# A change to a kernel

A Trainium2 kernel in Tile. Each change is traced through the code before it is run; then its result is given, and at the end why.

## The inputs

From the reference program:

~~~python
D_MODEL = 1024
BATCH = 1
SEQ = 128
DEPTH = 2
DEC_BATCH = 1
DEC_SEQ = 1024
PAST_LEN = 128
GRID_W = 64
N_MIXERS = 2
N_A = (DEPTH + 1) // 2
N_B = DEPTH // 2
HG_HEADS = 8
HG_DK = D_MODEL // HG_HEADS
HG_DV = D_MODEL // HG_HEADS
SCAN_CHUNK = 64
MIX_CHUNK = 128
ROWS_PER_CHUNK = MIX_CHUNK // GRID_W
CM_GROUPS = 8
CM_GROUP_W = D_MODEL // CM_GROUPS
D_FF = 4 * D_MODEL
N_MOD = 6
EPS = 1e-6
kernel_name = "hybrid_hgrn2_chunkmlp_diffusion_step"
_first_inputs = setup_inputs
_narrow_inputs = setup_inputs
~~~

The reference program's inputs, by name, type and shape:

~~~text
x_prompt: float32 [1, 128, 1024]
x_sample: float32 [1, 1024, 1024]
state_hgrn: float32 [1, 1, 2, 8, 128, 128]
c: float32 [1, 1024]
c_ctx: float32 [1024]
ada_w: float32 [2, 1024, 6144]
ada_b: float32 [2, 6144]
norm_mix_g: float32 [2, 1024]
norm_mlp_g: float32 [2, 1024]
mlp_w1: float32 [2, 1024, 4096]
mlp_w2: float32 [2, 4096, 1024]
hgrn_w_in: float32 [1, 1024, 5120]
hgrn_lb_logits: float32 [2, 2, 1024]
hgrn_onorm_g: float32 [1, 8, 128]
hgrn_w_out: float32 [1, 1024, 1024]
cm_w_in: float32 [1, 1024, 2048]
cm_ln_g: float32 [1, 1024]
cm_ln_b: float32 [1, 1024]
cm_w_s: float32 [1, 8, 128, 128]
cm_b_s: float32 [1, 8, 128]
cm_w_out: float32 [1, 1024, 1024]
final_norm_g: float32 [1024]
~~~

## The kernel

This version passes the check below.

~~~python
from contextlib import ExitStack
import concourse.bass as bass
import concourse.tile as tile
from concourse import mybir
from concourse._compat import with_exitstack
F32 = mybir.dt.float32
F32R = mybir.dt.float32r
U8 = mybir.dt.uint8
AF = mybir.ActivationFunctionType
ALU = mybir.AluOpType
PSUM = bass.MemoryType.PSUM
EPS = 1e-6
T = 1152
NC = 9
TB = 384
NTB = 3
KD = 8
V_NORM_MIX = 0
V_NORM_MLP = 16
V_FINAL = 32
V_LN_G = 40
V_LN_B = 48
V_ONORM = 56
V_LOGIT = 64
V_COND = 96
V_ADA_B = 112
V_COLS = 208
def cut(t, off, dims):
    a = t[:]
    return bass.AP(a.tensor, a.offset + off, [list(a.ap[0])] + [list(d) for d in dims])
@with_exitstack
def kernel_body(
    ctx: ExitStack,
    tc: tile.TileContext,
    xT: bass.AP,
    vecs: bass.AP,
    state: bass.AP,
    ada_w: bass.AP,
    w_in: bass.AP,
    w_out: bass.AP,
    w1: bass.AP,
    w2: bass.AP,
    cw_u: bass.AP,
    cw_v: bass.AP,
    cw_out: bass.AP,
    w_s: bass.AP,
    b_s: bass.AP,
    ident: bass.AP,
    sel: bass.AP,
    masks: bass.AP,
    yT: bass.AP,
    new_state: bass.AP,
):
    nc = tc.nc
    const = ctx.enter_context(tc.tile_pool(name="const", bufs=1))
    big = ctx.enter_context(tc.tile_pool(name="big", bufs=1))
    wpool = ctx.enter_context(tc.tile_pool(name="wpool", bufs=2))
    scr = ctx.enter_context(tc.tile_pool(name="scr", bufs=4))
    psum = ctx.enter_context(tc.tile_pool(name="psum", bufs=4, space=PSUM))
    vec_sb = const.tile([128, V_COLS], F32, name="vec_sb")
    nc.sync.dma_start(out=vec_sb, in_=vecs)
    id_sb = const.tile([128, 128], F32, name="id_sb")
    sel_sb = const.tile([128, 2], F32, name="sel_sb")
    mask_sb = const.tile([128, 7, 128], U8, name="mask_sb")
    ones_d = const.tile([128, 128], F32, name="ones_d")
    ones_h = const.tile([128, 128], F32, name="ones_h")
    eps_sb = const.tile([128, 1], F32, name="eps_sb")
    sc32 = const.tile([128, KD, 32], F32, name="sc32")
    sgc = const.tile([128, KD, 2], F32, name="sgc")
    mod = const.tile([128, 2, 48, 2], F32, name="mod")
    amod = const.tile([128, 4, KD, 2], F32, name="amod")
    lb = const.tile([128, 16], F32, name="lb")
    oml = const.tile([128, 16], F32, name="oml")
    lbm = const.tile([128, 16], F32, name="lbm")
    nc.vector.memset(ones_d, 1.0 / 1024.0)
    nc.vector.memset(ones_h, 1.0 / 128.0)
    nc.vector.memset(eps_sb, EPS)
    nc.vector.memset(sc32, 0.0)
    conds = vec_sb[:, V_COND:V_COND + 16].rearrange("p (k c) -> p k c", c=2)
    nc.scalar.activation(sgc, conds, AF.Sigmoid)
    nc.vector.tensor_tensor(out=sc32[:, :, 0:2], in0=conds, in1=sgc, op=ALU.mult)
    xtiles = {}
    def alloc_x():
        for k in range(KD):
            t = big.tile([128, T], F32, tag="X", name=f"x{k}", bufs=KD)
            xtiles[k] = t
    def ptile(name):
        return big.tile([128, TB], F32R, tag="P", name=name, bufs=48)
    def stile(name, n=TB):
        return scr.tile([128, n], F32, tag="s", name=name)
    def zps(name):
        return psum.tile([128, TB], F32, tag="z", name=name)
    def gps(name):
        return psum.tile([128, TB], F32, tag="g", name=name, bufs=3)
    def ranges(j):
        return [(0, 128, 0), (128, TB, 1)] if j == 0 else [(0, TB, 1)]
    def tbs(j):
        return slice(j * TB, (j + 1) * TB)
    specs = []
    for h in range(8):
        for sect in (3, 0, 1, 2, 4) if h == 0 else (4, 3, 0, 1, 2):
            specs.append((w_in[sect * 8 + h], [KD, 128], nc.gpsimd))
    for part in range(2):
        for p in range(4):
            specs.append((w_out[part, p], [2, 4, 128], nc.vector if part == 0 else nc.gpsimd))
    def mlp_specs(l):
        for b in range(8):
            for n in range(4):
                specs.append((w1[l, 4 * b + n], [KD, 128], nc.gpsimd if b == 0 else nc.vector))
            for p in range(4):
                specs.append((w2[l, b, p], [2, 4, 128], nc.gpsimd if b == 7 else nc.vector))
    mlp_specs(0)
    for half in range(2):
        for kp in range(4):
            specs.append((cw_v[half, kp], [2, 512], nc.gpsimd if half == 0 else nc.vector))
    for g in range(8):
        specs.append((cw_u[g], [KD, 128], nc.vector))
    for n in range(8):
        specs.append((cw_out[n], [KD, 128], nc.vector if n < 4 else nc.gpsimd))
    mlp_specs(1)
    wextra = []
    wrot = [0]
    raws = {}
    whl = {}
    wstate = {"load": 0, "split": 0, "use": 0}
    def w_load():
        i = wstate["load"]
        if i >= len(specs):
            return
        src, shape, _ = specs[i]
        raw = wpool.tile([128] + shape, F32, tag="raw", name="wraw", bufs=2)
        nc.sync.dma_start(out=raw, in_=src)
        raws[i] = raw
        wstate["load"] += 1
    def w_split():
        i = wstate["split"]
        if i >= len(specs):
            return
        if wstate["load"] <= i:
            w_load()
        _, shape, eng = specs[i]
        if wextra:
            wrot[0] = (wrot[0] + 1) % 5
            pool, sfx = (wextra[0], "x") if wrot[0] < 3 else (wpool, "")
        else:
            pool, sfx = wpool, ""
        raw = raws.pop(i)
        hi = pool.tile([128] + shape, F32R, tag="wh" + sfx, name="whi")
        lo = pool.tile([128] + shape, F32R, tag="wl" + sfx, name="wlo")
        nc.scalar.activation(hi, raw, AF.Copy)
        eng.tensor_tensor(out=lo, in0=raw, in1=hi.bitcast(F32), op=ALU.subtract)
        whl[i] = (hi, lo)
        wstate["split"] += 1
        w_load()
    def w_next():
        i = wstate["use"]
        wstate["use"] += 1
        while wstate["split"] <= i:
            w_split()
        return whl.pop(i)
    def w_ahead(depth=None):
        d = depth if depth is not None else (4 if wextra else 1)
        n = 0
        while wstate["split"] < wstate["use"] + d and n < 2:
            w_split()
            n += 1
    def mm3(ps, wh, wl, act, n):
        for k in range(n):
            ah, al = act(k)
            nc.tensor.matmul(ps, wh(k), ah, start=(k == 0), stop=False)
            nc.tensor.matmul(ps, wh(k), al, start=False, stop=False)
            nc.tensor.matmul(ps, wl(k), ah, start=False, stop=(k == n - 1))
    def mm_k(ps, w, act):
        mm3(ps, lambda k: w[0][:, k, :], lambda k: w[1][:, k, :], act, KD)
    def mm_p(ps, w, n2, act):
        mm3(ps, lambda k: w[0][:, n2, k, :], lambda k: w[1][:, n2, k, :], act, 4)
    def split(dst_h, dst_l, src, eng):
        nc.scalar.activation(dst_h, src, AF.Copy)
        eng.tensor_tensor(out=dst_l, in0=src, in1=dst_h.bitcast(F32), op=ALU.subtract)
    def ada_load(l, s, kp):
        raw = wpool.tile([128, 2, 512], F32, tag="raw", name="adar", bufs=2)
        nc.sync.dma_start(out=raw, in_=ada_w[l, s, kp])
        return raw
    def ada_gen(slabs):
        todo = [(l, s, kp) for l, s in slabs for kp in range(4)]
        raw = ada_load(*todo[0])
        ps = None
        for i, (l, s, kp) in enumerate(todo):
            yield
            if kp == 0:
                ps = psum.tile([128, 512], F32, tag="n", name="adaps", bufs=1)
            for k2 in range(2):
                kk = 2 * kp + k2
                g = kk % 4
                nc.tensor.matmul(ps[32 * g:32 * g + 32, :], sc32[:, kk, :], raw[:, k2, :],
                                 start=(kk < 4), stop=(kk >= 4))
            if i + 1 < len(todo):
                raw = ada_load(*todo[i + 1])
            if kp == 3:
                sbs = []
                for hf in range(2):
                    sb = stile("adas", 256)
                    nc.scalar.activation(sb, ps[:, hf * 256:(hf + 1) * 256], AF.Copy)
                    sbs.append(sb)
                yield
                pt = psum.tile([128, 4, 2], F32, tag="n", name="adapt", bufs=1)
                for q in range(4):
                    nc.tensor.matmul(pt[:, q, :], sbs[q // 2][:, (q % 2) * 128:(q % 2 + 1) * 128], sel_sb,
                                     start=True, stop=True)
                c0 = V_ADA_B + 48 * l + 4 * s
                nc.vector.tensor_tensor(out=mod[:, l, 4 * s:4 * s + 4, :], in0=pt,
                                        in1=vec_sb[:, c0:c0 + 4].unsqueeze(2).to_broadcast([128, 4, 2]), op=ALU.add)
    def make_a(i):
        l, sub = divmod(i, 2)
        sc = mod[:, l, 24 * sub + 8:24 * sub + 16, :]
        g0 = (V_NORM_MIX if sub == 0 else V_NORM_MLP) + 8 * l
        g = vec_sb[:, g0:g0 + 8].unsqueeze(2).to_broadcast([128, 8, 2])
        nc.vector.scalar_tensor_tensor(out=amod[:, i], in0=sc, scalar=1.0, in1=g, op0=ALU.add, op1=ALU.mult)
    accs = {}
    def sq_step(j, k):
        xs = xtiles[k][:, tbs(j)]
        if k == 0:
            acc = scr.tile([128, TB], F32, tag="acc", name="acc", bufs=1)
            nc.scalar.activation(acc, xs, AF.Square)
            accs[j] = acc
        else:
            sq = stile("sq")
            nc.scalar.activation(sq, xs, AF.Square)
            nc.gpsimd.tensor_tensor(out=accs[j], in0=accs[j], in1=sq, op=ALU.add)
    rstds = {}
    def rms_fin(j):
        ss = psum.tile([128, TB], F32, tag="n", name="ss", bufs=1)
        nc.tensor.matmul(ss, ones_d, accs.pop(j), start=True, stop=True)
        r = scr.tile([128, TB], F32, tag="rstd", name="rstd", bufs=1)
        nc.scalar.activation(r, ss, AF.Sqrt, bias=eps_sb[:, 0:1])
        nc.vector.reciprocal(r, r)
        rstds[j] = r
    H = {}
    def norm_k(i, j, k):
        l, sub = divmod(i, 2)
        r = rstds[j]
        t = stile("nt")
        hh = ptile("hh")
        hl = ptile("hl")
        for a, b, c in ranges(j):
            sl = slice(j * TB + a, j * TB + b)
            av = amod[:, i, k, c:c + 1]
            bv = mod[:, l, 24 * sub + k, c:c + 1]
            nc.vector.scalar_tensor_tensor(out=t[:, a:b], in0=xtiles[k][:, sl], scalar=av, in1=r[:, a:b],
                                           op0=ALU.mult, op1=ALU.mult)
            nc.scalar.activation(hh[:, a:b], t[:, a:b], AF.Identity, bias=bv)
            nc.vector.scalar_tensor_tensor(out=hl[:, a:b], in0=t[:, a:b], scalar=bv,
                                           in1=hh[:, a:b].bitcast(F32), op0=ALU.add, op1=ALU.subtract)
        H[k, j] = (hh, hl)
    def norm_gen(i, j):
        rms_fin(j)
        yield
        for k in range(KD):
            norm_k(i, j, k)
            yield
    def drain(g):
        for _ in g:
            pass
    def step(g):
        next(g, None)
    def hact(j):
        return lambda k: H[k, j]
    def resid(l, m, n, j, ps):
        for a, b, c in ranges(j):
            xs = xtiles[n][:, j * TB + a:j * TB + b]
            g = mod[:, l, 8 * m + n, c:c + 1]
            nc.vector.scalar_tensor_tensor(out=xs, in0=ps[:, a:b], scalar=g, in1=xs, op0=ALU.mult, op1=ALU.add)
    def idle():
        return iter(())
    def first_groups(body, pend):
        ws = [w_next()]
        for j in range(NTB):
            for i in range(3):
                if j == 0 and i > 0:
                    ws.append(w_next())
                body(i, ws[i], j)
                if j == 2:
                    w_ahead()
                step(pend)
                step(pend)
                if j == 1 and i == 2:
                    drain(pend)
    def tail_groups(bodies, make_norm, per_step):
        pend = idle()
        for j in range(NTB):
            for n, body in enumerate(bodies):
                step(pend)
                body(j)
                for _ in range(per_step if n else per_step - 1):
                    step(pend)
                if j == NTB - 1:
                    w_ahead()
            drain(pend)
            pend = make_norm(j)
        return pend
    with tc.manual_schedule():
        alloc_x()
        for j in range(NTB):
            for k in range(KD):
                nc.sync.dma_start(out=xtiles[k][:, tbs(j)], in_=xT[k, :, tbs(j)])
        nc.sync.dma_start(out=sel_sb, in_=sel)
        ada = ada_gen([(0, 2), (0, 3), (0, 0), (0, 1)])
        for k in range(KD):
            sq_step(0, k)
        for _ in ada:
            pass
        make_a(0)
        w_load()
        w_split()
        nc.sync.dma_start(out=id_sb, in_=ident)
        for lev in range(7):
            mk = stile("mk", 128)
            nc.sync.dma_start(out=mk, in_=masks[:, lev, :])
            nc.vector.tensor_copy(mask_sb[:, lev, :], mk)
        l0 = vec_sb[:, V_LOGIT:V_LOGIT + 16]
        l1 = vec_sb[:, V_LOGIT + 16:V_LOGIT + 32]
        nc.vector.tensor_tensor(out=lbm, in0=l0, in1=l1, op=ALU.max)
        nc.vector.tensor_tensor(out=lb, in0=l0, in1=lbm, op=ALU.subtract)
        nc.vector.tensor_tensor(out=oml, in0=l1, in1=lbm, op=ALU.subtract)
        nc.scalar.activation(lb, lb, AF.Exp)
        nc.scalar.activation(oml, oml, AF.Exp)
        nc.vector.tensor_tensor(out=oml, in0=oml, in1=lb, op=ALU.add)
        nc.vector.reciprocal(lbm, oml)
        nc.vector.tensor_tensor(out=lb, in0=lb, in1=lbm, op=ALU.mult)
        nc.vector.tensor_scalar(out=oml, in0=lb, scalar1=-1.0, scalar2=1.0, op0=ALU.mult, op1=ALU.add)
        drain(norm_gen(0, 0))
        def start_norms():
            for j in (1, 2):
                for k in range(KD):
                    sq_step(j, k)
                yield
                g = norm_gen(0, j)
                for _ in g:
                    yield
        pend0 = start_norms()
        OG = {}
        ogt = {}
        with tc.tile_pool(name="gla", bufs=1, reuse_waits="tile") as gla:
            def z_groups(h):
                st = {}
                def silu(dst):
                    def f(j, ps):
                        s = stile("sig")
                        nc.scalar.activation(s, ps, AF.Sigmoid)
                        nc.vector.tensor_tensor(out=dst[:, tbs(j)], in0=ps, in1=s, op=ALU.mult)
                    return f
                def vtok(vt):
                    def f(j, ps):
                        s = stile("vT")
                        nc.scalar.activation(s, ps, AF.Copy)
                        return lambda: vtr(vt, j, s)
                    return f
                def vtr(vt, j, s):
                    tp = gps("vtp")
                    for c in range(3):
                        nc.tensor.transpose(tp[:, c * 128:(c + 1) * 128], s[:, c * 128:(c + 1) * 128], id_sb)
                    nc.scalar.activation(vt[:, 3 * j:3 * j + 3, :], tp.rearrange("p (c v) -> p c v", v=128), AF.Copy)
                def gate(F, d):
                    def f(j, ps):
                        Fs = F[:, d, tbs(j)]
                        nc.scalar.activation(Fs, ps, AF.Sigmoid)
                        nc.gpsimd.tensor_scalar(out=Fs, in0=Fs, scalar1=oml[:, 8 * d + h:8 * d + h + 1],
                                                scalar2=lb[:, 8 * d + h:8 * d + h + 1], op0=ALU.mult, op1=ALU.add)
                    return f
                evs = {}
                def begin(sect):
                    w = w_next()
                    if sect == 4:
                        og = big.tile([128, T], F32, tag="X", name=f"og{h}", bufs=KD)
                        ogt[h] = og
                        st["og"] = og
                        ev = silu(og)
                    elif sect == 3:
                        st["v"] = gla.tile([128, NC, 128], F32, tag="vtok", name="vtok", bufs=2)
                        ev = vtok(st["v"])
                    elif sect == 0:
                        st["q"] = gla.tile([128, T], F32, tag="q", name="q")
                        ev = silu(st["q"])
                    else:
                        if sect == 1:
                            st["F"] = gla.tile([128, 2, T], F32, tag="F", name="F")
                        ev = gate(st["F"], sect - 1)
                    evs[sect] = (w, ev)
                if h == 0:
                    seq = [(3, 0), (0, 0), (3, 1), (0, 1), (3, 2), (0, 2)]
                    seq += [(sect, j) for sect in (1, 2, 4) for j in range(NTB)]
                else:
                    seq = [(sect, j) for sect in (4, 3, 0, 1, 2) for j in range(NTB)]
                post = None
                for sect, j in seq:
                    if sect not in evs:
                        begin(sect)
                    w, ev = evs[sect]
                    ps = zps("zps")
                    mm_k(ps, w, hact(j))
                    if post:
                        post()
                    post = ev(j, ps)
                    if (j == 0 and h + j + (sect in (1, 2, 4)) > 0) or (h == 0 and sect == 3 and j == 2):
                        w_ahead()
                    yield st
                if post:
                    post()
            order = [(0, 0), (1, 2), (0, 1), (1, 1), (0, 2), (1, 0)]
            def gla_gen(h, st):
                q, F, vt, og = st["q"], st["F"], st["v"], st["og"]
                K = gla.tile([128, 2, T], F32, tag="K", name="K")
                Q = gla.tile([128, 2, T], F32, tag="Q", name="Q")
                A = gla.tile([128, NC, 128], F32, tag="A", name="A")
                TT = gla.tile([128, T + T // 2], F32, tag="TT", name="TT")
                for j in range(NTB):
                    nc.gpsimd.tensor_scalar(out=K[:, :, tbs(j)], in0=F[:, :, tbs(j)], scalar1=-1.0, scalar2=1.0,
                                            op0=ALU.mult, op1=ALU.add)
                ks = gla.tile([128, T], F32, tag="km", name="ks", bufs=2)
                nc.vector.tensor_tensor(out=ks, in0=K[:, 0, :], in1=K[:, 1, :], op=ALU.add)
                nc.vector.tensor_tensor(out=Q[:, 0, :], in0=q, in1=F[:, 1, :], op=ALU.mult)
                nc.vector.tensor_tensor(out=Q[:, 1, :], in0=q, in1=F[:, 0, :], op=ALU.mult)
                def kmix(hh):
                    return cut(K, 0, [[2 * hh, T // (2 * hh)], [T + hh, 2], [1, hh]])
                def kview(km, hh):
                    return km.rearrange("p (b two i) -> p b two i", two=2, i=hh)
                km = gla.tile([128, T], F32, tag="km", name="km", bufs=2)
                nc.scalar.activation(kview(km, 1), kmix(1), AF.Copy)
                yield
                yield
                for j in range(NTB):
                    ps = gps("aps")
                    for c in range(3):
                        t0 = (3 * j + c) * 128
                        nc.tensor.matmul(ps[:, c * 128:(c + 1) * 128], ks[:, t0:t0 + 128], q[:, t0:t0 + 128],
                                         start=True, stop=True)
                    nc.scalar.activation(A[:, 3 * j:3 * j + 3, :], ps.rearrange("p (c t) -> p c t", t=128), AF.Copy)
                yield
                Tcur, t0c = F, 0
                hh = 1
                for lev in range(7):
                    nb = T // (2 * hh)
                    n = T // hh
                    Tn, t0n = TT, (0 if lev % 2 == 0 else T)
                    pss = []
                    for j in range(NTB):
                        ps = gps("lps")
                        pss.append(ps)
                        for c in range(3):
                            t0 = (3 * j + c) * 128
                            qm = cut(Q, t0, [[2 * hh, 64 // hh], [T + hh, 2], [1, hh]])
                            nc.tensor.matmul(ps[:, c * 128:(c + 1) * 128], km[:, t0:t0 + 128], qm,
                                             start=True, stop=True)
                    nc.gpsimd.tensor_tensor(out=cut(Tn, t0n, [[1, n]]), in0=cut(Tcur, t0c, [[2, n]]),
                                            in1=cut(Tcur, t0c + 1, [[2, n]]), op=ALU.mult)
                    nc.vector.tensor_tensor(out=kmix(hh), in0=kview(km, hh),
                                            in1=cut(Tcur, t0c + 1, [[2, nb], [n - 1, 2], [0, hh]]), op=ALU.mult)
                    if lev < 6:
                        km = gla.tile([128, T], F32, tag="km", name="km", bufs=2)
                        nc.scalar.activation(kview(km, 2 * hh), kmix(2 * hh), AF.Copy)
                    q0 = cut(Q, 0, [[2 * hh, nb], [1, hh]])
                    q1 = cut(Q, T + hh, [[2 * hh, nb], [1, hh]])
                    nc.vector.tensor_tensor(out=q0, in0=q0, in1=cut(Tcur, t0c + n + 1, [[2, nb], [0, hh]]), op=ALU.mult)
                    nc.vector.tensor_tensor(out=q1, in0=q1, in1=cut(Tcur, t0c, [[2, nb], [0, hh]]), op=ALU.mult)
                    for j in range(NTB):
                        nc.vector.copy_predicated(A[:, 3 * j:3 * j + 3, :],
                                                  mask_sb[:, lev:lev + 1, :].to_broadcast([128, 3, 128]),
                                                  pss[j].rearrange("p (c t) -> p c t", t=128))
                    Tcur, t0c = Tn, t0n
                    hh *= 2
                    yield
                S = []
                for d in range(2):
                    Sd = gla.tile([128, 8, 128], F32, tag="km", name=f"S{d}", bufs=2)
                    S.append(Sd)
                    nc.sync.dma_start(out=Sd[:, 0 if d == 0 else 7, :], in_=state[d, h])
                for part in range(2):
                    for d, j in order[3 * part:3 * part + 3]:
                        tp = gps("ktp")
                        for c in range(3):
                            t0 = (3 * j + c) * 128
                            nc.tensor.transpose(tp[:, c * 128:(c + 1) * 128], K[:, d, t0:t0 + 128], id_sb)
                        nc.scalar.activation(K[:, d, tbs(j)], tp, AF.Copy)
                    yield
                for part in range(2):
                    for d, j in order[3 * part:3 * part + 3]:
                        ups = gps("ups")
                        cs = [3 * j + c for c in range(3)]
                        cs = [c for c in cs[::-1] if c != 1] if d == 1 else [c for c in cs if c != 8]
                        for c in cs:
                            nc.tensor.matmul(ups[:, (c % 3) * 128:(c % 3 + 1) * 128], K[:, d, c * 128:(c + 1) * 128],
                                             vt[:, c, :], start=True, stop=True)
                        for c in cs:
                            u = ups[:, (c % 3) * 128:(c % 3 + 1) * 128]
                            if c == 0:
                                so = stile("so", 128)
                                nc.scalar.activation(so, u, AF.Copy)
                                nc.sync.dma_start(out=new_state[d, h], in_=so)
                                continue
                            i0 = c - 1
                            i1 = i0 + 1 if d == 0 else i0 - 1
                            dc = TT[:, 9 * d + c:9 * d + c + 1]
                            nc.vector.scalar_tensor_tensor(out=S[d][:, i1, :], in0=S[d][:, i0, :], scalar=dc, in1=u,
                                                           op0=ALU.mult, op1=ALU.add)
                    yield
                osqs = {}
                def o_part(j):
                    ops = gps("ops")
                    for c in range(3):
                        ci = 3 * j + c
                        o = ops[:, c * 128:(c + 1) * 128]
                        tk = slice(ci * 128, (ci + 1) * 128)
                        nc.tensor.matmul(o, vt[:, ci, :], A[:, ci, :], start=True, stop=(ci == 0))
                        if ci > 0:
                            nc.tensor.matmul(o, S[0][:, ci - 1, :], Q[:, 1, tk], start=False, stop=False)
                            nc.tensor.matmul(o, S[1][:, ci - 1, :], Q[:, 0, tk], start=False, stop=True)
                    ogs = og[:, tbs(j)]
                    osq = stile("osq")
                    nc.scalar.activation(osq, ops, AF.Square)
                    nc.vector.scalar_tensor_tensor(out=ogs, in0=ops, scalar=vec_sb[:, V_ONORM + h:V_ONORM + h + 1],
                                                   in1=ogs, op0=ALU.mult, op1=ALU.mult)
                    osqs[j] = osq
                def o_norm(j):
                    ogs = og[:, tbs(j)]
                    ss = gps("oss")
                    nc.tensor.matmul(ss, ones_h, osqs[j], start=True, stop=True)
                    r = stile("orstd")
                    nc.scalar.activation(r, ss, AF.Sqrt, bias=eps_sb[:, 0:1])
                    nc.vector.reciprocal(r, r)
                    nc.vector.tensor_tensor(out=ogs, in0=ogs, in1=r, op=ALU.mult)
                o_part(0)
                o_part(1)
                yield
                o_norm(0)
                o_part(2)
                o_norm(1)
                o_norm(2)
                yield
            def split_og(h, j):
                oh = ptile("oh")
                ol = ptile("ol")
                split(oh, ol, ogt[h][:, tbs(j)], nc.gpsimd)
                OG[h, j] = (oh, ol)
            def out_group(part, w, np_, n2, j):
                ps = zps("wops")
                mm_p(ps, w, n2, lambda k: OG[4 * part + k, j])
                resid(0, 2, 2 * np_ + n2, j, ps)
            ada = ada_gen([(0, s) for s in range(4, 12)])
            cur = idle()
            prev = idle()
            slot = 0
            for h in range(8):
                for st in z_groups(h):
                    step(prev)
                    step(cur)
                    if slot % 3 == 1:
                        step(ada)
                    if h == 0:
                        for _ in range(5):
                            step(pend0)
                    slot += 1
                drain(prev)
                prev, cur = cur, gla_gen(h, st)
                step(cur)
            drain(ada)
            make_a(1)
            for j in range(NTB):
                for h in range(4):
                    split_og(h, j)
            alloc_x()
            for k in range(4):
                nc.sync.dma_start(out=xtiles[k], in_=xT[k])
            for np_ in range(3):
                w = w_next()
                for n2 in range(2):
                    for j in range(NTB):
                        out_group(0, w, np_, n2, j)
                        if j == 0 and n2 == 0:
                            w_ahead()
                        step(prev)
                        step(cur)
                        if np_ == 1 and n2 == 0:
                            for h in range(4, 7):
                                split_og(h, j)
                            if j == 2:
                                for k in range(4, 7):
                                    nc.sync.dma_start(out=xtiles[k], in_=xT[k])
            drain(prev)
            drain(cur)
            for j in range(NTB):
                split_og(7, j)
            nc.sync.dma_start(out=xtiles[7], in_=xT[7])
        rest = ctx.enter_context(tc.tile_pool(name="rest", bufs=3, reuse_waits="tile"))
        wextra.append(rest)
        w = w_next()
        for n2 in range(2):
            for j in range(NTB):
                out_group(0, w, 3, n2, j)
                w_ahead()
        ws = {}
        def wo_body(np_, n2):
            def f(j):
                if np_ not in ws:
                    ws[np_] = w_next()
                out_group(1, ws[np_], np_, n2, j)
                sq_step(j, 2 * np_ + n2)
            return f
        pend = tail_groups([wo_body(p, n2) for p in range(4) for n2 in range(2)], lambda j: norm_gen(1, j), 2)
        def mlp(l, pend, make_norm, yp, ada):
            hid = {}
            def a_body(n, w, j):
                ps = zps("aps1")
                mm_k(ps, w, hact(j))
                rl = stile("rl")
                nc.scalar.activation(rl, ps, AF.Relu)
                sq = stile("sqh")
                nc.scalar.activation(sq, rl, AF.Square)
                hh = yp.tile([128, TB], F32R, tag="Y", name="hidh")
                hl = yp.tile([128, TB], F32R, tag="Y", name="hidl")
                split(hh, hl, sq, nc.vector)
                hid[n % 4, j] = (hh, hl)
            def b_body(w, np_, n2, j):
                ps = zps("bps")
                mm_p(ps, w, n2, lambda k: hid[k, j])
                resid(l, 5, 2 * np_ + n2, j, ps)
            for blk in range(8):
                if blk == 0:
                    first_groups(a_body, pend)
                    todo = [3]
                else:
                    todo = range(4 * blk, 4 * blk + 4)
                for n in todo:
                    w = w_next()
                    for j in range(NTB):
                        a_body(n, w, j)
                        if j == 0:
                            w_ahead()
                        step(ada)
                if blk < 7:
                    for np_ in range(4):
                        w = w_next()
                        for n2 in range(2):
                            for j in range(NTB):
                                b_body(w, np_, n2, j)
                                if j == 0 and n2 == 0:
                                    w_ahead()
                        step(ada)
                else:
                    ws = {}
                    def t_body(np_, n2):
                        def f(j):
                            if np_ not in ws:
                                ws[np_] = w_next()
                            b_body(ws[np_], np_, n2, j)
                            sq_step(j, 2 * np_ + n2)
                        return f
                    drain(ada)
                    if l == 0:
                        make_a(2)
                        make_a(3)
                    return tail_groups([t_body(p, n2) for p in range(4) for n2 in range(2)], make_norm, 2)
        with tc.tile_pool(name="y0", bufs=24, reuse_waits="tile") as yp:
            pend = mlp(0, pend, lambda j: norm_gen(2, j), yp, ada_gen([(1, s) for s in range(12)]))
        def gmlp(gm, pend):
            v = gm.tile([128, NC, 1024], F32, name="v")
            for half in range(2):
                ws = [w_next()]
                for c in range(NC):
                    j, o = divmod(c, 3)
                    ps = psum.tile([128, 512], F32, tag="z", name="vps")
                    for k in range(KD):
                        if len(ws) <= k // 2:
                            ws.append(w_next())
                        wh, wl = ws[k // 2]
                        ah = H[k, j][0][:, o * 128:(o + 1) * 128]
                        al = H[k, j][1][:, o * 128:(o + 1) * 128]
                        nc.tensor.matmul(ps, ah, wh[:, k % 2, :], start=(k == 0), stop=False)
                        nc.tensor.matmul(ps, ah, wl[:, k % 2, :], start=False, stop=False)
                        nc.tensor.matmul(ps, al, wh[:, k % 2, :], start=False, stop=(k == KD - 1))
                    nc.scalar.activation(v[:, c, half * 512:(half + 1) * 512], ps, AF.Gelu_apprx_tanh)
                    if half == 0 and c < 6:
                        step(pend)
                        step(pend)
                        if c == 5:
                            drain(pend)
                    if c >= 1:
                        w_ahead(1)
                    if half == 1 and o == 2:
                        ln(gm, v, j)
            return v
        def ln(gm, v, j):
            mv = gm.tile([128, 3, 2], F32, tag="mv", name="mv", bufs=1)
            for i in range(3):
                bs = gm.tile([128, 2, 6], F32, tag="bs", name="bs", bufs=1)
                for q in range(2):
                    nc.vector.bn_stats(out=bs[:, q, :], in_=v[:, 3 * j + i, q * 512:(q + 1) * 512])
                nc.vector.bn_aggr(out=mv[:, i, :], in_=bs)
            rs = gm.tile([128, 3], F32, tag="lnr", name="lnr", bufs=1)
            nc.scalar.activation(rs, mv[:, :, 1], AF.Sqrt, bias=eps_sb[:, 0:1])
            nc.vector.reciprocal(rs, rs)
            for i in range(3):
                vc = v[:, 3 * j + i, :]
                nc.vector.tensor_scalar(out=vc, in0=vc, scalar1=mv[:, i, 0:1], scalar2=rs[:, i:i + 1],
                                        op0=ALU.subtract, op1=ALU.mult)
        def gmlp2(gm, v):
            US = {}
            c3 = "p (c t) -> p c t"
            def spatial(g, j, u, wsg, bias):
                sp = gps("sps")
                for c in range(3):
                    nc.tensor.matmul(sp[:, c * 128:(c + 1) * 128], v[:, 3 * j + c, g * 128:(g + 1) * 128], wsg,
                                     start=True, stop=True)
                s = stile("s")
                nc.vector.scalar_tensor_tensor(out=s.rearrange(c3, t=128), in0=sp.rearrange(c3, t=128),
                                               scalar=vec_sb[:, V_LN_G + g:V_LN_G + g + 1],
                                               in1=bias.unsqueeze(1).to_broadcast([128, 3, 128]),
                                               op0=ALU.mult, op1=ALU.add)
                us = v[:, 3 * j:3 * j + 3, g * 128:(g + 1) * 128]
                nc.vector.tensor_tensor(out=us, in0=s.rearrange(c3, t=128), in1=u.rearrange(c3, t=128), op=ALU.mult)
            def us_split(g, j):
                uh = ptile("uh")
                ul = ptile("ul")
                src = v[:, 3 * j:3 * j + 3, g * 128:(g + 1) * 128]
                nc.scalar.activation(uh.rearrange(c3, t=128), src, AF.Copy)
                eng = nc.gpsimd if g % 4 == 3 else nc.vector
                eng.tensor_tensor(out=ul.rearrange(c3, t=128), in0=src, in1=uh.bitcast(F32).rearrange(c3, t=128),
                                  op=ALU.subtract)
                US[g, j] = (uh, ul)
            for g in range(8):
                w = w_next()
                wsg = gm.tile([128, 128], F32, tag="wsg", name="wsg", bufs=1)
                nc.sync.dma_start(out=wsg, in_=w_s[g])
                bsg = gm.tile([128, 128], F32, tag="bsg", name="bsg", bufs=1)
                nc.sync.dma_start(out=bsg, in_=b_s[g:g + 1, :].to_broadcast([128, 128]))
                bias = bsg
                for j in range(NTB):
                    ps = zps("ups")
                    mm_k(ps, w, hact(j))
                    u = stile("u")
                    nc.scalar.activation(u, ps, AF.Gelu_apprx_tanh)
                    if j == 0:
                        w_ahead()
                        rps = psum.tile([128, 128], F32, tag="g", name="rowsum", bufs=3)
                        nc.tensor.matmul(rps, ones_h, wsg, start=True, stop=True)
                        nc.vector.scalar_tensor_tensor(out=bias, in0=rps, scalar=lnb[:, g:g + 1],
                                                       in1=bsg, op0=ALU.mult, op1=ALU.add)
                    spatial(g, j, u, wsg, bias)
                    if g == 7:
                        for gg in range(8):
                            us_split(gg, j)
            def o_body(n, w, j):
                ps = zps("cops")
                mm_k(ps, w, lambda k: US[k, j])
                resid(1, 2, n, j, ps)
            for n in range(5):
                w = w_next()
                for j in range(NTB):
                    o_body(n, w, j)
                    if j == 0:
                        w_ahead()
                    if j == 1:
                        sq_step(0, n)
            ws = {}
            def t_body(i):
                def f(j):
                    if i not in ws:
                        ws[i] = w_next()
                    o_body(5 + i, ws[i], j)
                    if j > 0:
                        for k in ((0, 1), (2, 3), (4,))[i]:
                            sq_step(j, k)
                    sq_step(j, 5 + i)
                return f
            return tail_groups([t_body(i) for i in range(3)], lambda j: norm_gen(3, j), 3)
        lnb = const.tile([128, KD], F32, name="lnb")
        nc.vector.tensor_scalar(out=lnb, in0=vec_sb[:, V_LN_B:V_LN_B + 8], scalar1=128.0, scalar2=None, op0=ALU.mult)
        with tc.tile_pool(name="gm", bufs=1, reuse_waits="tile") as gm:
            v = gmlp(gm, pend)
            pend = gmlp2(gm, v)
        def final_gen(j):
            rms_fin(j)
            yield
            r = rstds[j]
            for k in range(KD):
                y = stile("y")
                nc.vector.scalar_tensor_tensor(out=y, in0=xtiles[k][:, tbs(j)],
                                               scalar=vec_sb[:, V_FINAL + k:V_FINAL + k + 1], in1=r,
                                               op0=ALU.mult, op1=ALU.mult)
                nc.sync.dma_start(out=yT[k, :, tbs(j)], in_=y)
                yield
        with tc.tile_pool(name="y1", bufs=24, reuse_waits="tile") as yp:
            drain(mlp(1, pend, final_gen, yp, idle()))
def _layout(i):
    import numpy as np
    def f(a):
        return np.ascontiguousarray(a)
    def cols(a):
        return a.reshape(-1, 128).T
    out = {}
    x = np.concatenate([i["x_prompt"][0], i["x_sample"][0]], axis=0)
    out["xT"] = f(x.T.reshape(KD, 128, T))
    cond = np.stack([cols(i["c_ctx"]), cols(i["c"][0])], axis=2).reshape(128, 16)
    out["vecs"] = f(np.concatenate([
        cols(i["norm_mix_g"]), cols(i["norm_mlp_g"]), cols(i["final_norm_g"]),
        cols(i["cm_ln_g"][0]), cols(i["cm_ln_b"][0]), cols(i["hgrn_onorm_g"][0]),
        cols(i["hgrn_lb_logits"]), cond, cols(i["ada_b"])], axis=1))
    out["state"] = f(i["state_hgrn"][0, 0])
    out["ada_w"] = f(i["ada_w"].reshape(2, 4, 2, 128, 12, 512).transpose(0, 4, 1, 3, 2, 5))
    out["w_in"] = f(i["hgrn_w_in"][0].reshape(8, 128, 40, 128).transpose(2, 1, 0, 3))
    out["w_out"] = f(i["hgrn_w_out"][0].reshape(2, 4, 128, 4, 2, 128).transpose(0, 3, 2, 4, 1, 5))
    out["w1"] = f(i["mlp_w1"].reshape(2, 8, 128, 32, 128).transpose(0, 3, 2, 1, 4))
    out["w2"] = f(i["mlp_w2"].reshape(2, 8, 4, 128, 4, 2, 128).transpose(0, 1, 4, 3, 5, 2, 6))
    cw = i["cm_w_in"][0]
    out["cw_u"] = f(cw[:, :1024].reshape(8, 128, 8, 128).transpose(2, 1, 0, 3))
    out["cw_v"] = f(cw[:, 1024:].reshape(4, 2, 128, 2, 512).transpose(3, 0, 2, 1, 4))
    out["cw_out"] = f(i["cm_w_out"][0].reshape(8, 128, 8, 128).transpose(2, 1, 0, 3))
    out["w_s"] = f(i["cm_w_s"][0].transpose(0, 2, 1))
    out["b_s"] = f(i["cm_b_s"][0])
    out["ident"] = np.eye(128, dtype=np.float32)
    sel = np.zeros((128, 2), np.float32)
    sel[0::32, 0] = 1.0
    sel[1::32, 1] = 1.0
    out["sel"] = sel
    s = np.arange(128)[:, None, None]
    t = np.arange(128)[None, None, :]
    h = (1 << np.arange(7))[None, :, None]
    out["masks"] = f(((s // (2 * h) == t // (2 * h)) & (s // h != t // h)).astype(np.float32))
    return out
_OUTS = [("yT", (KD, 128, T)), ("new_state", (2, 8, 128, 128))]
def kernel(**inputs):
    import numpy as np
    import concourse.bacc as bacc
    from concourse.bass_utils import run_bass_kernel_spmd
    nc = bacc.Bacc("TRN2", target_bir_lowering=False, num_devices=1)
    arrays = _layout({k: np.asarray(v) for k, v in inputs.items()})
    args = [nc.dram_tensor(n, a.shape, mybir.dt.from_np(a.dtype), kind="ExternalInput").ap() for n, a in arrays.items()]
    for n, shape in _OUTS:
        args.append(nc.dram_tensor(n, shape, F32, kind="ExternalOutput").ap())
    with tile.TileContext(nc) as tc:
        kernel_body(tc, *args)
    r = run_bass_kernel_spmd(nc, [arrays], core_ids=[0]).results[0]
    y = np.ascontiguousarray(r["yT"].reshape(1024, T).T)
    return y[:128].reshape(1, 128, 1024), y[128:].reshape(1, 1024, 1024), r["new_state"].reshape(1, 1, 2, 8, 128, 128)
~~~

## The check

Each version is built for the chip and then run in the instruction-level simulator with its race detector on. The run must end, and the outputs must be finite and agree with the reference within bounds. A version can fail by a data race, a semaphore race, a deadlock, NaN or inf, wrong values, a read of memory that it has not written, or a refusal by the build. The simulator fills memory that was never written with NaN and refuses most reads of bytes that still belong to an earlier tile. Tile gives a tile its slot at its first write; tiles of one tag take their slots in the order in which the code first writes them, while other ready work may be reordered; a deadlock over slots is found when the kernel is built.

## Change 1, to the kernel above

~~~diff
--- before.py
+++ after.py
@@ -140,8 +140,8 @@
             w_load()
         _, shape, eng = specs[i]
         if wextra:
-            wrot[0] = (wrot[0] + 1) % 5
-            pool, sfx = (wextra[0], "x") if wrot[0] < 3 else (wpool, "")
+            wrot[0] = (wrot[0] + 1) % 4
+            pool, sfx = (wextra[0], "x") if wrot[0] < 2 else (wpool, "")
         else:
             pool, sfx = wpool, ""
         raw = raws.pop(i)
@@ -159,7 +159,7 @@
             w_split()
         return whl.pop(i)
     def w_ahead(depth=None):
-        d = depth if depth is not None else (4 if wextra else 1)
+        d = depth if depth is not None else (3 if wextra else 1)
         n = 0
         while wstate["split"] < wstate["use"] + d and n < 2:
             w_split()
@@ -177,25 +177,29 @@
     def split(dst_h, dst_l, src, eng):
         nc.scalar.activation(dst_h, src, AF.Copy)
         eng.tensor_tensor(out=dst_l, in0=src, in1=dst_h.bitcast(F32), op=ALU.subtract)
+    ada_pool = [wpool, "raw", 2]
     def ada_load(l, s, kp):
-        raw = wpool.tile([128, 2, 512], F32, tag="raw", name="adar", bufs=2)
+        pool, tag, bufs = ada_pool
+        raw = pool.tile([128, 2, 512], F32, tag=tag, name="adar", bufs=bufs)
         nc.sync.dma_start(out=raw, in_=ada_w[l, s, kp])
         return raw
-    def ada_gen(slabs):
+    def ada_gen(slabs, depth=1, tag="n"):
         todo = [(l, s, kp) for l, s in slabs for kp in range(4)]
-        raw = ada_load(*todo[0])
+        bufs = 1 if tag == "n" else 4
+        ahead = [ada_load(*t) for t in todo[:depth]]
         ps = None
         for i, (l, s, kp) in enumerate(todo):
             yield
             if kp == 0:
-                ps = psum.tile([128, 512], F32, tag="n", name="adaps", bufs=1)
+                ps = psum.tile([128, 512], F32, tag=tag, name="adaps", bufs=bufs)
+            raw = ahead.pop(0)
             for k2 in range(2):
                 kk = 2 * kp + k2
                 g = kk % 4
                 nc.tensor.matmul(ps[32 * g:32 * g + 32, :], sc32[:, kk, :], raw[:, k2, :],
                                  start=(kk < 4), stop=(kk >= 4))
-            if i + 1 < len(todo):
-                raw = ada_load(*todo[i + 1])
+            if i + depth < len(todo):
+                ahead.append(ada_load(*todo[i + depth]))
             if kp == 3:
                 sbs = []
                 for hf in range(2):
@@ -203,7 +207,7 @@
                     nc.scalar.activation(sb, ps[:, hf * 256:(hf + 1) * 256], AF.Copy)
                     sbs.append(sb)
                 yield
-                pt = psum.tile([128, 4, 2], F32, tag="n", name="adapt", bufs=1)
+                pt = psum.tile([128, 4, 2], F32, tag=tag, name="adapt", bufs=bufs)
                 for q in range(4):
                     nc.tensor.matmul(pt[:, q, :], sbs[q // 2][:, (q % 2) * 128:(q % 2 + 1) * 128], sel_sb,
                                      start=True, stop=True)
@@ -270,6 +274,17 @@
             xs = xtiles[n][:, j * TB + a:j * TB + b]
             g = mod[:, l, 8 * m + n, c:c + 1]
             nc.vector.scalar_tensor_tensor(out=xs, in0=ps[:, a:b], scalar=g, in1=xs, op0=ALU.mult, op1=ALU.add)
+    def qstep(queue):
+        while queue:
+            try:
+                next(queue[0])
+                return True
+            except StopIteration:
+                queue.pop(0)
+        return False
+    def qdrain(queue):
+        while qstep(queue):
+            pass
     def idle():
         return iter(())
     def first_groups(body, pend):
@@ -278,39 +293,50 @@
             for i in range(3):
                 if j == 0 and i > 0:
                     ws.append(w_next())
+                if i == 0 and j < 2:
+                    while len(pend) > 2 - j:
+                        qstep(pend)
                 body(i, ws[i], j)
                 if j == 2:
                     w_ahead()
-                step(pend)
-                step(pend)
+                for _ in range(3):
+                    qstep(pend)
                 if j == 1 and i == 2:
-                    drain(pend)
-    def tail_groups(bodies, make_norm, per_step):
-        pend = idle()
+                    qdrain(pend)
+    def tail_groups(bodies, make_norm, per_step, lag):
+        queue = []
         for j in range(NTB):
             for n, body in enumerate(bodies):
-                step(pend)
+                if j and n == lag:
+                    queue.append(make_norm(j - 1))
                 body(j)
-                for _ in range(per_step if n else per_step - 1):
-                    step(pend)
+                for _ in range(per_step):
+                    qstep(queue)
                 if j == NTB - 1:
                     w_ahead()
-            drain(pend)
-            pend = make_norm(j)
-        return pend
+        queue.append(make_norm(NTB - 1))
+        return queue
     with tc.manual_schedule():
         alloc_x()
-        for j in range(NTB):
+        for k in range(KD):
+            nc.sync.dma_start(out=xtiles[k][:, tbs(0)], in_=xT[k, :, tbs(0)])
+        nc.sync.dma_start(out=sel_sb, in_=sel)
+        with tc.tile_pool(name="start", bufs=14, reuse_waits="tile") as sp:
+            ada_pool[:] = [sp, "ada", 14]
+            ada = ada_gen([(0, 2), (0, 3), (0, 0), (0, 1)], depth=14, tag="z")
+            step(ada)
             for k in range(KD):
-                nc.sync.dma_start(out=xtiles[k][:, tbs(j)], in_=xT[k, :, tbs(j)])
-        nc.sync.dma_start(out=sel_sb, in_=sel)
-        ada = ada_gen([(0, 2), (0, 3), (0, 0), (0, 1)])
-        for k in range(KD):
-            sq_step(0, k)
-        for _ in ada:
-            pass
+                sq_step(0, k)
+            rms_fin(0)
+            for _ in range(2):
+                step(ada)
+            w_load()
+            for j in (1, 2):
+                for k in range(KD):
+                    nc.sync.dma_start(out=xtiles[k][:, tbs(j)], in_=xT[k, :, tbs(j)])
+            drain(ada)
+            ada_pool[:] = [wpool, "raw", 2]
         make_a(0)
-        w_load()
         w_split()
         nc.sync.dma_start(out=id_sb, in_=ident)
         for lev in range(7):
@@ -328,7 +354,8 @@
         nc.vector.reciprocal(lbm, oml)
         nc.vector.tensor_tensor(out=lb, in0=lb, in1=lbm, op=ALU.mult)
         nc.vector.tensor_scalar(out=oml, in0=lb, scalar1=-1.0, scalar2=1.0, op0=ALU.mult, op1=ALU.add)
-        drain(norm_gen(0, 0))
+        for k in range(KD):
+            norm_k(0, 0, k)
         def start_norms():
             for j in (1, 2):
                 for k in range(KD):
@@ -590,7 +617,7 @@
             for j in range(NTB):
                 split_og(7, j)
             nc.sync.dma_start(out=xtiles[7], in_=xT[7])
-        rest = ctx.enter_context(tc.tile_pool(name="rest", bufs=3, reuse_waits="tile"))
+        rest = ctx.enter_context(tc.tile_pool(name="rest", bufs=2, reuse_waits="tile"))
         wextra.append(rest)
         w = w_next()
         for n2 in range(2):
@@ -605,7 +632,7 @@
                 out_group(1, ws[np_], np_, n2, j)
                 sq_step(j, 2 * np_ + n2)
             return f
-        pend = tail_groups([wo_body(p, n2) for p in range(4) for n2 in range(2)], lambda j: norm_gen(1, j), 2)
+        pend = tail_groups([wo_body(p, n2) for p in range(4) for n2 in range(2)], lambda j: norm_gen(1, j), 1, 3)
         def mlp(l, pend, make_norm, yp, ada):
             hid = {}
             def a_body(n, w, j):
@@ -658,11 +685,15 @@
                     if l == 0:
                         make_a(2)
                         make_a(3)
-                    return tail_groups([t_body(p, n2) for p in range(4) for n2 in range(2)], make_norm, 2)
+                    return tail_groups([t_body(p, n2) for p in range(4) for n2 in range(2)], make_norm, 1, 3)
         with tc.tile_pool(name="y0", bufs=24, reuse_waits="tile") as yp:
-            pend = mlp(0, pend, lambda j: norm_gen(2, j), yp, ada_gen([(1, s) for s in range(12)]))
+            with tc.tile_pool(name="adap", bufs=2, reuse_waits="tile") as ap:
+                ada_pool[:] = [ap, "ada", 2]
+                pend = mlp(0, pend, lambda j: norm_gen(2, j), yp, ada_gen([(1, s) for s in range(12)], depth=2))
         def gmlp(gm, pend):
             v = gm.tile([128, NC, 1024], F32, name="v")
+            while len(pend) > 2:
+                qstep(pend)
             for half in range(2):
                 ws = [w_next()]
                 for c in range(NC):
@@ -679,10 +710,13 @@
                         nc.tensor.matmul(ps, al, wh[:, k % 2, :], start=False, stop=(k == KD - 1))
                     nc.scalar.activation(v[:, c, half * 512:(half + 1) * 512], ps, AF.Gelu_apprx_tanh)
                     if half == 0 and c < 6:
-                        step(pend)
-                        step(pend)
+                        for _ in range(4):
+                            qstep(pend)
+                        if c == 2:
+                            while len(pend) > 1:
+                                qstep(pend)
                         if c == 5:
-                            drain(pend)
+                            qdrain(pend)
                     if c >= 1:
                         w_ahead(1)
                     if half == 1 and o == 2:
@@ -771,7 +805,7 @@
                             sq_step(j, k)
                     sq_step(j, 5 + i)
                 return f
-            return tail_groups([t_body(i) for i in range(3)], lambda j: norm_gen(3, j), 3)
+            return tail_groups([t_body(i) for i in range(3)], lambda j: norm_gen(3, j), 2, 1)
         lnb = const.tile([128, KD], F32, name="lnb")
         nc.vector.tensor_scalar(out=lnb, in0=vec_sb[:, V_LN_B:V_LN_B + 8], scalar1=128.0, scalar2=None, op0=ALU.mult)
         with tc.tile_pool(name="gm", bufs=1, reuse_waits="tile") as gm:
@@ -789,7 +823,7 @@
                 nc.sync.dma_start(out=yT[k, :, tbs(j)], in_=y)
                 yield
         with tc.tile_pool(name="y1", bufs=24, reuse_waits="tile") as yp:
-            drain(mlp(1, pend, final_gen, yp, idle()))
+            qdrain(mlp(1, pend, final_gen, yp, idle()))
 def _layout(i):
     import numpy as np
     def f(a):
~~~

### Trace

1. Hunks in order.
- `w_split`: the rotation goes from 5 to 4; weight slots go from 3 (`rest`) + 2 (`wpool`) to 2 + 2.
- `w_ahead`: default depth 4 becomes 3.
- `ada_load`/`ada_gen`: the pool, tag and depth can be chosen; the PSUM tag is "n" or "z".
- `qstep`/`qdrain`: norm generators are held in a list.
- `first_groups`: three steps per group, plus guards on the list length.
- `tail_groups`: norm j-1 is queued at body `lag` of j, not stepped before body 0. Touches "acc", "rstd", "s", "n".
- Start: a pool of 14 slabs; `rms_fin(0)` moves up; x for j = 1, 2 is loaded later.
- `rest` bufs 3 becomes 2; a new pool `adap` has 2 bufs.
- `gmlp`: steps through the queue; `w_ahead(1)` is unchanged.
- The tail calls take new arguments; the end uses `qdrain`.

2. Start pool. Is the space there? 14 tiles of 4096 B are 57344 B. `gla` later takes vtok 9216, q 4608, F, K, Q 9216 each, A 4608, TT 6912 and km 9216, together 62208 B over the same outer pools. The start pool is the smaller. `adap` adds 8192 B and `rest` loses 8192 B, so y0 + rest + adap stays at 61440 B.

3. Start order. `step(ada)` issues loads 0 to 13 and yields. Squares for j = 0 follow, then `rms_fin(0)` on tag "n". The next two steps run i = 0 and 1 and load slabs 14 and 15 into the slots of slabs 0 and 1, whose matmuls precede them. The ada PSUM tiles use "z" with 4 bufs, 512 fp32 = one bank each; z 4 + g 3 + n 1 = 8 banks. `mod` is written by `drain(ada)` before `make_a(0)`, and `rstds[0]` exists before `norm_k(0, 0, k)`. x for j = 1, 2 is loaded before `start_norms`. These places hold.

4. `tail_groups`, lag 3, per_step 1. For j = 1, body 0 calls `sq_step(1, 0)`, which takes the only "acc" slot, while acc 0 is read only by `rms_fin(0)` after body 3. Can ACT waiting there stop PE? Until that point PE needs only z slots, which DVE's `resid` frees, and weights held since j = 0. So the ss matmul runs and frees acc 0. Three sq tiles wait, out of 4 slots.

5. Same loop, j = 2. Steps taken in j = 1: rms_fin, k0 to k3. In j = 2, bodies 0 to 3 take k4 to k7, and body 4's step exhausts the generator and runs `rms_fin(1)`. In code order ACT waits at acc 2; DVE waits at hl of k4, which needs hh from ACT. z of body 0 is already freed by its `resid`; bodies 1 to 4 take four z slots, and the matmul of ss 1 follows. It just fits, and acc 1 is freed.

6. `gmlp2` tail, lag 1. For j = 2, `rms_fin(1)` comes after body 2. Seven sq tiles precede it against 4 slots, but the ss matmul is PE work that needs only acc 1 and "n". PE has z slots for bodies 1 and 2, so it arrives there. This closes too.

7. Queue lengths. After the first tail the queue is [norm 1 at k2, norm 2]; norm 0 is complete. `first_groups` with `len(pend) > 2 - j` finishes norm 1 before j = 1 and drains norm 2 at the end of j = 1, so H is written before each read. `gmlp` has guards at its start, at c == 2 and at c == 5. The ada generator passed to `mlp(0, ...)` starts after the drain, so "n" is not split between them.

8. Weight slots in the ordinary loops. One weight in use plus 3 ahead is 4, and with period 4 weight i+3 takes the slot of i-1, already read. In a tail, four weights p0 to p3 fill all four slots; at j = 2, body 0, `w_ahead` splits into the slots of p0 and p1. Their last readers are bodies 1 and 3. ACT waits for PE; by the z count of step 5 PE reaches them. Weight i+2 (split after body 1) needs p2, last read by body 5; `resid` of bodies 1 and 2 precedes the DVE wait at nt of k6, so z is available. No cycle here.

9. `gmlp`, half 0. Each half holds four weights: `if len(ws) <= k // 2: ws.append(w_next())` brings `ws` to kp0 to kp3 during c = 0, and every c from 0 to 8 reads all four. Previously five slots existed, so `w_ahead(1)` at c = 1 had one left. Now there are four. At c = 1, `split < use + 1` holds, so `w_split` makes kp4. By `% 4` it has the pool of kp0, and both tiles of that tag pair are live: two x tiles and two wpool tiles are all among kp0 to kp3.

10. What does the writer of kp4 wait for? `nc.scalar.activation(hi, raw, AF.Copy)` needs kp0 freed, that is, the matmuls of c = 8. It stands on ACT after the Gelu of c = 1 and before the Gelu of c = 2. PE continues: c = 2, 3, 4, 5 can take at most the four "z" slots, and c = 6 needs the slot of c = 2, which is freed by the Gelu of c = 2 on ACT, behind hi. The hh activations of the pending norms at c ≥ 2 stand behind it as well, so PE may stop even earlier. The Trainium skill's PSUM page states that the ScalarE queue is strict FIFO. The cycle: hi waits for PE c = 8; PE c = 6 waits for Gelu c = 2; Gelu c = 2 waits for hi.

11. Could reordering break it? If hi were deferred past the Gelus of c = 2 to 8, kp0 would be freed and the cycle would vanish. The body runs under `tc.manual_schedule()`, whose definition is not printed; its name suggests the code's order per engine. Under that order the cycle is certain. The case differs from steps 4 to 8, where PE could always reach the releasing matmul.

12. Weighing. No race, wrong index or space fault was found. The slot cycle in `gmlp`, four weights held in four slots plus one split ahead, is the one fault, and it would show when the kernel is built. The doubt is whether ACT work is moved past the blocked split. The forecast is a deadlock.

Verdict before the run: it deadlocks (chance of passing: 23 in 100).

### Result

The version deadlocked.

~~~text
DeadlockException: Deadlock detected!
Tile wraw_15131 (needed by I-15132, InstDMACopy from kernel.py::132) is waiting for a slot of tag 'raw' of pool 'wpool' (bufs=2); all of that tag's slots are held by wraw_14814, wraw_14900.
Tile whi_14896 (needed by I-14898, InstActivation from kernel.py::150) is waiting for a slot of tag 'whx' of pool 'rest' (bufs=2); all of that tag's slots are held by whi_14596, whi_14810.
Tile vps_15042 (needed by I-15043, InstMatmult from kernel.py::708) is waiting for a slot of tag 'z' of pool 'psum' (bufs=4); all of that tag's slots are held by vps_14902, vps_14952, vps_14990, vps_15016.
If the tiles on a line above must be live at the same time, raise bufs= for their tag or give some of them another tag.
  line 873, in kernel: with tile.TileContext(nc) as tc:
~~~

## Trying a fix

Steps 9 and 10 found it. `whi_14896` is the hi tile of kp4, refused in `whx` (2 slots); `vps_15042` is c = 6, behind the four z tiles of c = 2 to 5. `wraw_15131` waits behind the unfinished splits. A repair can place the split after the last reader, in both halves.

~~~diff
--- before.py
+++ after.py
@@ -718,5 +718,5 @@
                         if c == 5:
                             qdrain(pend)
-                    if c >= 1:
+                    if c == NC - 1:
                         w_ahead(1)
                     if half == 1 and o == 2:
~~~

The split now follows the c = 8 matmuls and Gelu, so each hi waits only for PE work that precedes it. Half 1 gets kp4 this way, and kp5 to kp7 take the remaining freed slots at c = 0; `cw_u` 0 follows likewise. No space is added. The risk is a fault hidden behind this one: the lag 1 tail of `gmlp2`, with one "acc" slot, or `mlp(1)`. Its z count closes by hand, so a pass is likely. Chance of passing: 87 in 100.

The patched version passed the check.

The run confirms that placing `w_ahead(1)` after c = 8 removes the deadlock and that the later tails close; the patched version was not run on a chip. The patch cures the fault in both halves and keeps every cut of slots. No slot is free for kp4's split before k = 1 of c = 8, so the split itself could move up only a little. The patch also delays the load of kp5, which `w_split` issues after it and which has a free `raw` slot at c = 1; in half 1 the same holds for `cw_u` 0 and the load of `cw_u` 1.

## Why change 1 failed

The deciding rule comes from the code and the message: when all slots of its tag are held, a tile gets its slot only when an earlier tile of that tag is released, and here the release stood behind the wait. Before the change, `rest` with 3 slots and `wpool` with 2 held the four weights of a half and left a fifth slot for kp4, so `w_ahead(1)` at c = 1 did not have to wait for c = 8.

On a chip. The build stops while the instructions are being ordered, so no program exists and nothing reaches a chip.

The trace in hindsight. Steps 9 and 10 decided it, and the message bears them out.

One side remark in step 10 is false: "PE may stop even earlier". The norms of j = 1 end within c = 1, before the split; those issued at c = 2 and 3 are k2 to k7 of j = 2, first read at c = 6. So PE stops at c = 6, as reported.

Step 11 rested on a guess about the unprinted `tc.manual_schedule()`. The result settles that doubt for this split: it was not moved past the Gelus. The message names no cycle in the start pool or the tails, the patched version passed with both unchanged, and the space sums in step 2 recount correctly.

To carry over. When a change cuts the slots of a rotating weight buffer, count at each prefetch the weights still to be read in the loop, and check whether the blocked prefetch stands, on its engine, ahead of the evacuations that let the last reader run.
